# A change to a kernel

A Trainium2 kernel in raw Bass. Each change is traced through the code before it is run; then its result is given, and at the end why.

## The inputs

From the reference program:

~~~python
D_MODEL = 1024
BATCH = 1
SEQ = 512
DEPTH = 1
HEAD_DIM = 64
DIFF_HEADS = 8
DIFF_VDIM = 2 * HEAD_DIM
NSA_HEADS = 16
NSA_GROUPS = 4
NSA_HPG = NSA_HEADS // NSA_GROUPS
CMP_BLOCK = 32
CMP_STRIDE = 16
CMP_HIDDEN = 256
SEL_BLOCK = 64
SEL_TOP = 16
WINDOW = 512
FORCED_SCORE = 1e4
D_FF = 4 * D_MODEL
ROPE_THETA = 10000.0
EPS = 1e-6
Q_BLOCK = 128
DIFF_QK = DIFF_HEADS * 2 * HEAD_DIM
DIFF_V = DIFF_HEADS * DIFF_VDIM
NSA_Q = NSA_HEADS * HEAD_DIM
NSA_KV = NSA_GROUPS * HEAD_DIM
NSA_GATE = NSA_HEADS * 3
MERGE_GATE = 2 * D_MODEL
COLUMN_SPLITS = (DIFF_QK, DIFF_QK, DIFF_V, NSA_Q, NSA_KV, NSA_KV, NSA_KV, NSA_KV, NSA_KV, NSA_KV, NSA_GATE, MERGE_GATE)
D_IN = DIFF_QK * 2 + DIFF_V + NSA_Q + 6 * NSA_KV + NSA_GATE + MERGE_GATE
DEPTH_2 = 2
N_HEADS_A = D_MODEL // HEAD_DIM
WIDTH_A = N_HEADS_A * HEAD_DIM
N_Q_HEADS_B = D_MODEL // HEAD_DIM
N_KV_HEADS_B = 4
GROUP_B = N_Q_HEADS_B // N_KV_HEADS_B
WIDTH_B = N_Q_HEADS_B * HEAD_DIM
WINDOW_2 = 128
def setup_inputs(seed=0):
    out = dict(first_inputs(seed))
    for name, value in second_inputs(seed + 1).items():
        if name != "x":
            out[name + "_2"] = value
    return out
def setup_inputs(seed=0):
    import zlib
    import numpy as np
    out = dict(_drawn_inputs(seed))
    spreads = {}
    factors = {'ln_mix_g': 3.172,
     'diff_q_norm_g': 5.131,
     'diff_k_norm_g': 6.444,
     'diff_lambda_q1': 8.0,
     'diff_lambda_k2': 3.293,
     'diff_subln_g': 5.649,
     'nsa_q_norm_g': 8.0,
     'nsa_k_norm_g': 8.0,
     'cmp_pos_k': 8.0,
     'cmp_pos_v': 3.539,
     'ln_mlp_g': 3.121,
     'norm_a_g_2': 8.0,
     'b_forget_2': 8.0,
     'qnorm_a_g_2': 8.0,
     'knorm_a_g_2': 8.0,
     'kv_norm_g_2': 8.0,
     'knorm_b_g_2': 8.0,
     'norm_b_g_2': 8.0,
     'qnorm_b_g_2': 8.0,
     'sinks_2': 55.136}
    for name, (base, spread) in spreads.items():
        noise = np.random.default_rng([zlib.crc32(name.encode()), seed]).standard_normal(out[name].shape)
        drawn = base * np.exp(spread * noise) if base else spread * noise
        out[name] = __import__('jax').numpy.asarray(drawn.astype(out[name].dtype))
    for name, factor in factors.items():
        out[name] = (out[name] * factor).astype(out[name].dtype)
    return out
~~~

## The kernel

This version passes the check below. Parts that the changes do not touch are left out, as marked.

~~~python
import math
from contextlib import ExitStack
import concourse.bass as bass
import numpy as np
from concourse import mybir
F32 = mybir.dt.float32
F32R = mybir.dt.float32r
BF16 = mybir.dt.bfloat16
I32 = mybir.dt.int32
ALU = mybir.AluOpType
ACT = mybir.ActivationFunctionType
AX = mybir.AxisListType
P = 128
S = 512
NT = S // P
D = 1024
KT = D // P
HD = 64
# ... lines 19 to 26 left out
ROT2 = 16
# ... lines 28 to 37 left out
SETS = ("dq", "dk", "nq", "ks", "kw", "fq", "fk", "sk", "sq")
QUERY_SETS = ("dq", "nq", "fq", "sq")
W = 512
UK = 4
def plan():
    runs = {}
    runs["diff_in"] = (
        [(f"dq{i}", "w_in", DQ + W * i, 0, 2, "tok", "ht", ("norm", W * i, 8, "dq")) for i in range(2)]
        + [(f"dk{i}", "w_in", DK + W * i, 0, 2, "tok", "ht", ("norm", 1024 + W * i, 8, "dk")) for i in range(2)]
        + [(f"dv{i}", "w_in", DV + W * i, 0, 2, "tok", "ht", ("plain", 2048 + W * i)) for i in range(2)])
    runs["diff_side"] = [("mgate", "w_in", MG, 0, 4, "side", "ht", ("side",))]
    runs["nsa_in"] = (
        [(f"pd{i}", "w_proj_diff", W * i, 0, 2, "col", "ys", ("gate_mul", i)) for i in range(2)]
        + [("kc", "w_in", KC, 0, 2, "tok", "ht", ("plain", 1024))]
        + [(f"nq{i}", "w_in", NQ + W * i, 0, 2, "tok", "ht", ("norm", W * i, 8, "nq")) for i in range(2)]
# ... lines 53 to 55 left out
    runs["merge"] = (
        [(f"mg1{i}", "w_in", MG + D + W * i, 0, 2, "col", "ht", ("gate", i)) for i in range(2)]
        + [(f"pn{i}", "w_proj_nsa", W * i, 0, 2, "col", "ys", ("mix", i)) for i in range(2)])
    runs["merge"] += [(f"wo{i}", "w_out", W * i, 0, 2, "tok", "ht", ("residual", i)) for i in range(2)]
    half = FF // 2
    runs["mlp"] = sum([
        [(f"up{h}{i}", "w_mlp_up", half * h + W * i, 0, 2, "col", "ht", ("relu2", i)) for i in range(4)]
        + [(f"dn{h}{i}", "w_mlp_down", W * i, half * h, 4, "tok", "uu", ("residual", i)) for i in range(2)]
        for h in range(2)], [])
    runs["fox_in"] = (
        [("fq0", "w_in_a_2", FQ, 0, 2, "tok", "ht", ("norm", 0, 8, "fq")),
         ("fg", "w_in_a_2", FG, 0, 0, "narrow", "ht", ("narrow", 16)),
         ("fq1", "w_in_a_2", FQ + W, 0, 2, "tok", "ht", ("norm", W, 8, "fq"))]
        + [(f"fk{i}", "w_in_a_2", FK + W * i, 0, 2, "tok", "ht", ("norm", 1024 + W * i, 8, "fk")) for i in range(2)]
        + [(f"fv{i}", "w_in_a_2", FV + W * i, 0, 2, "tok", "ht", ("plain", 2048 + W * i)) for i in range(2)])
    runs["fox_side"] = [("fgate", "w_in_a_2", FGATE, 0, 4, "side", "ht", ("side",))]
    runs["fox_out"] = [(f"foa{i}", "w_out_a_2", W * i, 0, 2, "tok", "ht", ("residual", i)) for i in range(2)]
    runs["swa_in"] = (
        [("skv", "w_kv_2", 0, 0, 2, "tok", "ht", ("norm", 1024, 4, "sk"))]
        + [(f"sq{i}", "w_in_b_2", W * i, 0, 2, "tok", "ht", ("norm", W * i, 8, "sq")) for i in range(2)])
    runs["swa_side"] = [("sgate", "w_in_b_2", D, 0, 4, "side", "ht", ("side",))]
    runs["swa_out"] = [(f"sob{i}", "w_out_b_2", W * i, 0, 2, "tok", "ht", ("residual", i)) for i in range(2)]
    out, unit, group, normed, turned, relus, tables, freed = {}, 0, 0, 0, 0, 0, [], {"act": 0, "dve": 0}
    for name, groups in runs.items():
        out[name] = []
        for n, w, c, r, units, kind, src, then in groups:
# ... lines 82 to 87 left out
            out[name].append(dict(by=by, freed=freed.get(by), name=n, weight=w, col=c, row=r, units=units, kind=kind, src=src, then=then,
                                  unit=unit, group=group, normed=normed, rotated=rotated, turned=turned,
# ... lines 90 to 93 left out
            out[name][-1]["ln"] = (3 if n == "skv" else 4) if name in ("swa_in", "swa_side") else None
            out[name][-1]["late"] = LATE.get(name)
            relus += then[0] == "relu2"
            normed += then[0] == "norm"
# ... lines 98 to 101 left out
LATE = {"diff_in": 0, "diff_side": 0, "nsa_in": 0, "mlp": 1, "fox_in": 2, "fox_side": 2, "swa_in": 3, "swa_side": 3}
TURN_BACK = {"up00": 1, "fq0": 2, "skv": 3}
class Unit:
    def __init__(self, n, slot, half):
        self.n, self.slot, self.half = n, slot, half
# ... lines 107 to 110 left out
    def first(self):
        return isinstance(self.n, int) and self.n < 2
class Attention:
    def __init__(self, name, units, stage=0, banded=False, lead=0, run=None):
        self.sink = int(name == "swa")
        self.name, self.units, self.stage, self.banded = name, units, stage, banded
        self.is_diff, self.is_nsa, self.is_fox, self.is_swa = (name == x for x in ("diff", "nsa", "fox", "swa"))
# ... lines 118 to 126 left out
    def keys_of(self, m):
        return m // 2 if self.is_swa else m
# ... lines 129 to 140 left out
    def new_keys(self, m):
        return m % 2 == 0 if self.is_swa else True
# ... lines 143 to 177 left out
def program(nc, I, out):
    RUNS = plan()
    LAST = {a: [g for r in RUNS.values() for g in r if g["by"] == a][-1]["freed"] for a in ("act", "dve")}
    with ExitStack() as ctx:
        KB = 1024
        at = {"ht": 0, "raw": 32, "spl": 48, "qkv": 80, "mx": 128, "y": 144, "sc": 160}
        arena = ctx.enter_context(nc.sbuf_tensor("arena", [P, 188 * KB // 4], F32))
        base = nc.sbuf_base - 188 * KB
        def region(name, where, shape, dt=F32, plus=0):
            return nc.alloc_sbuf_tensor_at(name, [P, *shape], dt, offset=base + at[where] * KB + plus)
        def sb(name, shape, dt=F32):
            return ctx.enter_context(nc.sbuf_tensor(name, [P, *shape], dt))
        def sem(name):
            return ctx.enter_context(nc.semaphore(name))
        HT = region("ht", "ht", [2, KT, S], F32R)
        RAW = region("raw", "raw", [2, UK, W])
        SPL = region("spl", "spl", [2, 2, UK, W], F32R)
        PB = region("pb", "spl", [2, 2, 1280])
        QKV = region("qkv", "qkv", [NT, 3072])
        YS = region("ys", "qkv", [2, KT, S], F32R)
        GG = region("gg", "qkv", [KT, S], plus=32 * KB)
        UU = region("uu", "qkv", [2, 2 * KT, S], F32R)
        MX = region("mx", "mx", [KT, S])
        Y = region("y", "y", [KT, S])
        X = region("x_res", "y", [NT, D])
        XN = region("xn", "sc", [NT, D])
        SQ = region("sq", "sc", [NT, W])
        R2 = region("r2", "sc", [4, W], plus=8 * KB)
        STQ = region("stq", "sc", [2, NT, P])
        STV = region("stv", "sc", [2, NT, P], plus=4 * KB)
        QKT = region("qkt", "sc", [2, 2, 2, S], F32R, plus=8 * KB)
        PT = [region("pt0", "sc", [2, S], plus=24 * KB),
              region("pt1", "spl", [2, S], plus=28 * KB)]
        PTS = [region("pts0", "sc", [2, S], plus=24 * KB), region("pts1", "sc", [2, S])]
        CK = region("ck", "y", [2, S], BF16, plus=12 * KB)
        RB = {"diff": region("rbd", "sc", [S], plus=4 * KB)[:], "merge": region("rbm", "sc", [S], plus=20 * KB)[:],
              "fox": region("rbf", "y", [S], plus=14 * KB)[:], "swa": QKV[:, 3, 1536:1536 + S]}
        TH = region("th", "sc", [2, S], plus=4 * KB)
        YR = region("yr", "y", [2, S])
        TS = region("ts", "sc", [2, S])
        YD = {HI: 0, LO: D}
        PBS = {"diff": [region(f"pbd{i}", "y", [2, S], plus=4 * KB * (i + 1)) for i in range(3)],
               "fox": [region(f"pbf{i}", "y", [2, S], plus=4 * KB * i) for i in range(3)],
               "swa": [region(f"pbs{i}", "qkv", [2, S], plus=6 * KB + 12 * KB * i) for i in range(3)]}
        C3 = region("c3", "sc", [3, S], BF16, plus=8 * KB)
        CREM = region("crem", "sc", [2, S], plus=12 * KB)
        W1 = region("w1", "y", [16, CMP_HIDDEN])
        XK = region("xk", "sc", [16, GROUPS, N_CMP], plus=8 * KB)
        HID = region("hid", "sc", [2, GROUPS * N_CMP], plus=21 * KB)
        QC = region("qc", "y", [KT, S])
        CP = region("cp", "sc", [GROUPS, NT, 4, 32], plus=16 * KB)
        PC = region("pc", "sc", [GROUPS, S], plus=16 * KB)
# ... lines 230 to 237 left out
        LNR = region("lnr", "sc", [P], plus=20 * KB)
        LAMV = region("lamv", "sc", [4, HD], plus=27 * KB)
        SS, RT, XS = sb("ss", [NT * 8]), sb("rt", [NT * 8]), sb("xs", [4, NT])
        NM, LS, RR, RG = [sb(x, [2, 2, NT]) for x in ("nm", "ls", "rr", "rg")]
        NW = region("nw", "sc", [KT, 48], plus=16 * KB)
        NWS = region("nws", "qkv", [NT, 3072], F32R)
        NCM = region("ncm", "sc", [S], plus=18 * KB)
        W2S, POS = sb("w2s", [2, 2, HD]), sb("pos", [2, 16])
        COSC, SINC = sb("cosc", [HD // 2]), sb("sinc", [HD // 2])
        CTC = region("ctc", "sc", [2, HD], plus=22 * KB)
        CKR = region("ckr", "sc", [2, HD], plus=22 * KB + 512)
        KDC, CS = sb("kdc", [2, HD]), sb("cs", [4])
        SEL = region("sel", "sc", [GROUPS, P], plus=24 * KB)
        BLK = region("blk", "sc", [P], plus=26 * KB)
        KBD, VB = sb("kbd", [GROUPS, 2, 32]), sb("vb", [GROUPS, P])
        CMA, CMB, CM1 = sb("cma", [NT, 32]), sb("cmb", [NT, 32], BF16), sb("cm1", [NT])
        LC = region("lc", "sc", [4, GROUPS * NT * 4], plus=27 * KB)
# ... lines 255 to 257 left out
        FL = region("fl", "sc", [8, NT, 16], plus=24 * KB)
        CUM = region("cum", "sc", [S], plus=26 * KB)
        CZ = region("cz", "sc", [S], plus=22 * KB)
        ANG = region("ang", "sc", [4, NT, ROT2 // 2], plus=24 * KB)
        POSF = region("posf", "sc", [NT], plus=25 * KB)
        BF, SINK = sb("bf", [16]), sb("sink", [16])
        POSI, INV = sb("posi", [NT], I32), sb("inv", [ROT2 // 2])
# ... lines 265 to 269 left out
        ACC = {"mx": MX, "gg": GG}
# ... lines 271 to 274 left out
        n_sq, n_red, n_ms, n_rt, n_rs, n_qs, n_rot, n_qc, n_done, tab = [sem(x) for x in (
            "n_sq", "n_red", "n_ms", "n_rt", "n_rs", "n_qs", "n_rot", "n_qc", "n_done", "tab")]
# ... lines 277 to 289 left out
        A = {a.name: {k: sem(f"{a.name}_{k}") for k in (
            "stage", "vstage0", "vstage1", "tq", "tk", "th", "qt", "kt", "s", "mx", "e", "r", "scaled",
            "pt_tr", "pt_a", "pt_b", "v", "o") + ("rg",)} for a in (NSA,)}
        BESIDE = {k: sem(f"beside_{k}") for k in (
            "tq", "tk", "th", "qt", "kt", "s", "mx", "e", "r", "scaled", "pt_tr", "pt_a", "pt_b", "v", "o",
# ... lines 295 to 297 left out
        IN_DIFF = dict(tq=8, tk=8, th=16, qt=8, kt=8, s=64, mx=64, e=32, r=32, scaled=32, pt_tr=32, pt_a=32, pt_b=0,
                       v=32, o=8, tile=4, zed=8, tanh=8, kept=0, gated=0)
        IN_FOX = dict(tq=8, tk=8, th=16, qt=8, kt=8, s=64, mx=64, e=32, r=32, scaled=32, pt_tr=32, pt_a=32, pt_b=32,
                      v=32, o=8, tile=4, zed=8, tanh=8, kept=8, gated=8)
        d_less, d_gain, y_eps = sem("d_less"), sem("d_gain"), sem("y_eps")
        def need(a, k, n):
            return BESIDE[k], n + (0 if a.is_diff else IN_DIFF[k]) + (IN_FOX[k] if a.is_swa else 0)
# ... lines 305 to 329 left out
        NEXT_GROUP = [RUNS[r][0]["group"] for r in ("diff_in", "mlp", "fox_in", "swa_in")]
# ... lines 331 to 333 left out
            return 4 * (1 - SIDE[a.name]["group"] % 2) + 2 * (s % 2) + h
        def turn_bank(a, n):
            return 4 * (SIDE[a.name]["group"] % 2) + n
        PT_BANK, X_BANK, PV_BANK, SIDE_BANK = 0, 1, 2, 3
        def first_bank(a, m, i):
            return score_bank(a, 1, 0) if m and i else turn_bank(a, 2 * m + i)
        def side_bank(a, k):
            return score_bank(a, 1, 1) if k == 1 and a.lead == 2 else turn_bank(a, SIDE_BANK)
        def turned_at(a, m, i):
            if m < 2:
                return by_tile(PS[:, first_bank(a, m, i)])
            if a.is_diff:
                return by_tile(PS[:, turn_bank(a, X_BANK)])
            b = turn_bank(a, PT_BANK)
            return PS[:, b:b + 2, 256:512]
        def turned_to(a, m, slot, i, half):
            return by_tile(QKT[:, slot, i, half]) if m < 2 or a.is_diff else QKT[:, slot, i, half].rearrange("p (b n) -> p b n", b=2)
        def wide(x):
            return x.rearrange("p k (b n) -> p (k b) n", n=SIDE_W)
        def kept_output(m):
            return QKV[:, :, P * m:P * m + P]
        def diff_output(half, k):
            return NWS[:, :, YD[half] + P * k:YD[half] + P * k + P]
        def by_tile(x):
            return x.rearrange("p (t n) -> p t n", n=P)
        LAST_TWO = {k: RUNS[r][-2:] for r, k in (("merge", 1), ("mlp", 2), ("fox_out", 3))}
        def row_count(k):
            return x_rs, k + 1
        def row_kept(name):
            return r_kept, 1 + ("diff", "merge", "fox", "swa").index(name)
        def row_spread(name):
            return r_spread, 1 + ("diff", "merge", "fox", "swa").index(name)
        def row_bank(name):
            return 4 * (1 - RUNS["merge"][0]["group"] % 2) + 3 if name == "merge" else 4 * (SIDE[name]["group"] % 2) + 3
        def reach(eng, s, value):
            if not (isinstance(value, int) and value <= 0):
                eng.wait_ge(s, value)
        def over_units(eng, a, step):
# ... lines 372 to 381 left out
        def _(sp):
            def weights(groups, skip=0, only=None):
                units = [(g, u) for g in groups for u in range(g["units"])][skip:][:only]
                for g, u in units:
# ... lines 386 to 390 left out
                    src = src[r:r + UK * P, g["col"]:g["col"] + W].rearrange("(k p) n -> p k n", p=P)
                    sp.dma_start(RAW[:, n % 2], src).then_inc(raw_full[n % 2], 16)
            def narrow_weights(g, used=0):
# ... lines 394 to 396 left out
                src = I[g["weight"]][0][:, g["col"]:g["col"] + n].rearrange("(k p) n -> p k n", p=P)
                sp.dma_start(NW[:, :, 0:n], src).then_inc(nw_full, 16)
            def side_weights(a, j):
# ... lines 400 to 402 left out
                c = g["col"] + SIDE_W * j
# ... lines 404 to 412 left out
            def stage_units(a, pieces):
# ... lines 414 to 419 left out
                def v(m):
                    if not m.first():
# ... lines 422 to 453 left out
            sp.wait_ge(n_done, 8)
            sp.wait_ge(freed["act"], RUNS["nsa_in"][-1]["freed"])
            sp.wait_ge(q_s, GROUPS)
            def nsa_pieces(m):
                k = 1536 + 512 * m.slot + HD * (m.half // 2)
                src = QKV[:, :, bass.ds(k, HD)]
                return ([(STQ[:, 0], QKV[:, :, bass.ds(P * m.half, P)]),
                         (STQ[:, 1, :, 0:HD], src), (STQ[:, 1, :, HD:P], src)],
                        (STV[:, m.slot, :, 0:HD], QKV[:, :, bass.ds(k + 256, HD)]))
# ... lines 463 to 497 left out
            weights(RUNS["swa_in"])
# ... lines 499 to 501 left out
            first, second = RUNS["swa_out"]
            sp.wait_ge(freed["dve"], first["freed"])
            sp.dma_start(out[0][:, 0:W].rearrange("(t p) n -> p t n", p=P), X[:, :, 0:W]).then_inc(out_done, 16)
            for t in range(NT):
                sp.wait_ge(*((x_res, (NT - 1) * (TAIL - 1) + t + 1) if t < NT - 1 else (freed["dve"], second["freed"])))
                sp.dma_start(out[0][P * t:P * t + P, W:D], X[:, t, W:D]).then_inc(out_done, 16)
            sp.wait_ge(out_done, 16 * (NT + 1))
        @block.scalar
        def _(act):
# ... lines 511 to 530 left out
            def split_hi(n, hold=()):
# ... lines 532 to 540 left out
                if n in LN_OF_UNIT:
                    for k in range(UK):
                        kt = UK * (n - RUNS["swa_in"][0]["unit"]) % KT + k
# ... lines 544 to 551 left out
            def evict(g):
# ... lines 553 to 580 left out
                if then[0] in ("norm", "plain"):
                    k = g["late"]
                    act.wait_ge(*row_count(k))
                    for t in range(NT):
                        last = act.activation(QKV[:, t, then[1]:then[1] + W], PS[:, b0 + t], ACT.Copy,
# ... lines 586 to 600 left out
            def root(g):
                if g["then"][0] == "norm":
                    n, heads = g["normed"], g["then"][2]
                    act.wait_ge(n_ms, n + 1)
                    act.activation(RT[:, 0:NT * heads], SS[:, 0:NT * heads], ACT.Sqrt).then_inc(n_rt, 1)
            def run(groups, hold=(), primed=False, follow=False, first=None, at={}, between={}, norm=0):
                units = [(g, u) for g in groups for u in range(g["units"])]
# ... lines 608 to 612 left out
                if first:
                    first()
                for k, g in enumerate(groups):
                    if k in at:
                        at[k]()
                    if k:
                        evict(groups[k - 1])
                        if g["kind"] == "narrow" and g["then"][1] == 48:
                            narrow_out(g)
                        root(groups[k - 1])
                    for u in range(g["units"]):
                        ahead = norm and k == len(groups) - 1 and u == g["units"] - 2
                        if ahead:
                            first_half(norm, groups)
                        if g["unit"] + u + 2 < end:
                            split_hi(g["unit"] + u + 2)
                        if ahead:
                            second_squares(norm, g)
                        if u == 0 and k in between:
                            between[k]()
                if norm:
# ... lines 634 to 640 stand in the diff
                               scale=1.0 if k == 3 else LNG[:, k, kt:kt + 1]).then_inc(x_hi, 1)
            def norm_x():
                act.wait_ge(ln_in, 16 * 5 + 2)
                for kt in range(NT):
                    high_x(0, kt)
                split_hi(0)
                for kt in range(NT, KT):
                    high_x(0, kt)
                split_hi(1)
                for t in range(NT):
                    act.activation(XN[:, t], X[:, t], ACT.Square, accum_out=XS[:, 1, t:t + 1]).then_inc(x_sq, 1)
                act.wait_ge(x_ms, 1)
                act.activation(XS[:, 2], XS[:, 1], ACT.Sqrt).then_inc(x_rt, 1)
            def first_half(k, groups):
                act.wait_ge(freed["dve"], groups[-2]["freed"])
                for t in range(NT):
                    act.activation(XN[:, t, 0:W], X[:, t, 0:W], ACT.Square, accum_out=XS[:, 0, t:t + 1])
                act.wait_ge(unit_used, groups[-1]["unit"] + groups[-1]["units"] - 1)
                for kt in range(NT):
                    high_x(k, kt)
            def second_squares(k, g):
                for t in range(NT):
                    act.wait_ge(*((x_res, (NT - 1) * (k - 1) + t + 1) if t < NT - 1 else (freed["dve"], g["freed"])))
                    act.activation(XN[:, t, W:D], X[:, t, W:D], ACT.Square, accum_out=XS[:, 3, t:t + 1])\
# ... lines 665 to 671 left out
            def keep_row(name):
                act.wait_ge(*row_spread(name))
                if name == "diff":
                    act.wait_ge(n_done, RUNS["diff_in"][3]["normed"] + 1)
# ... lines 676 to 678 left out
            def attend(a):
                s = A[a.name]
                def exps(m, t):
                    idx = NT - 1 - t
                    if idx == 0 and not m.first():
                        act.wait_ge(s["pt_tr"], 4 * (m.n - 1))
                    w = a.width(t) + a.sink
                    for h in range(2):
                        act.wait_ge(s["mx"], 8 * m.n + 2 * idx + h + 1)
# ... lines 688 to 697 left out
                def high_qk(m, i):
                    act.wait_ge(s["tk" if i else "tq"], m.n + 1)
                    if i == 0 and not m.first():
# ... lines 701 to 726 left out
            def attend_beside(a):
                s, g = A[a.name], SIDE[a.name]
                def exps(n):
# ... lines 730 to 733 left out
                    for h in range(2):
                        act.wait_ge(*need(a, "mx", 2 * n + h + 1))
# ... lines 736 to 765 left out
                def high_y(m):
                    act.wait_ge(y_t, m + 1)
                    act.activation(diff_output(HI, m), by_tile(PS[:, turn_bank(a, X_BANK)]), ACT.Copy, scale=SUBG[:])\
                       .then_inc(y_hi, 1)
                def split(n):
                    for j, k in a.split_in(n):
                        u = g["unit"] + j
                        if k == 0:
                            act.wait_ge(raw_full[u % 2], 16 * (u // 2 + 1))
                            act.wait_ge(unit_used, u - 1)
                        eighth_hi(u, k)
                def gated_high(k):
                    act.wait_ge(*need(a, "gated", k + 1))
                    act.activation(HT[:, HI, k], MX[:, k], ACT.Copy).then_inc(y_hi, 1)
                if a.is_fox:
                    act.wait_ge(cum_out, 16)
# ... lines 782 to 787 stand in the diff
                    tanh(k)
                exps(0)
                for n in range(a.steps + 2):
                    m, i = divmod(n, NT)
                    if n + 1 < a.steps:
                        exps(n + 1)
                    if i == 1 and m:
                        keep(m - 1)
                    if 1 <= n <= a.steps:
                        turned(n - 1)
                        if a.turn_with(n - 1):
                            high(*a.turn_with(n - 1))
                    if a.is_diff and a.high_y_in(n) is not None:
                        high_y(a.high_y_in(n))
                    if i == 2 and a.tile_at(m - 1) is not None:
                        tanh(a.tile_at(m - 1))
# ... lines 804 to 877 left out
            run(RUNS["merge"], hold=[(A["nsa"]["pt_tr"], 4 * NSA.units)], follow=True, first=split_y,
# ... lines 879 to 888 left out
            run(RUNS["swa_in"], primed=True, follow=True, between={2: lambda: keep_row("swa")})
# ... lines 890 to 892 left out
        def _(dve):
# ... lines 894 to 916 left out
            def split_lo(n):
# ... lines 918 to 921 left out
                if n in LN_OF_UNIT:
                    for k in range(UK):
                        kt = UK * (n - RUNS["swa_in"][0]["unit"]) % KT + k
# ... lines 925 to 936 left out
            def make_tables(name):
                k = SETS.index(name)
                if name == "sk":
# ... lines 940 to 943 left out
                if name in ("sk", "sq"):
                    half, cos, sin = ROT2 // 2, ANG[:, 3], ANG[:, 2]
                rot = 2 * half
                def gains(a, b):
                    return g[:, a:b].unsqueeze(1).to_broadcast([P, NT, b - a])
                dve.tensor_tensor(c[:, :, 0:half], cos, gains(0, half), ALU.mult)
                dve.tensor_tensor(c[:, :, half:rot], cos, gains(half, rot), ALU.mult)
                if rot < HD:
                    dve.tensor_copy(c[:, :, rot:HD], gains(rot, HD))
                dve.scalar_tensor_tensor(s[:, :, 0:half], sin, -1.0, gains(half, rot), ALU.mult, ALU.mult)
                dve.tensor_tensor(s[:, :, half:rot], sin, gains(0, half), ALU.mult).then_inc(tab, 1)
            made = []
            def norm_one(g):
                if g["then"][0] != "norm":
                    return
                _, col, heads, name = g["then"]
                n = g["normed"]
                if g["rotated"] and name not in made:
                    made.append(name)
                    make_tables(name)
                q = QKV[:, :, col:col + HD * heads].rearrange("p t (h d) -> p t h d", d=HD)
                ss = SS[:, 0:NT * heads].rearrange("p (t h) -> p t h", t=NT)
                rt = RT[:, 0:NT * heads].rearrange("p (t h) -> p t h", t=NT)
                dve.wait_ge(n_sq, n + 1)
                dve.tensor_reduce(ss, SQ[:, :, 0:HD * heads].rearrange("p t (h d) -> p t h d", d=HD), AX.X, ALU.add)\
                   .then_inc(n_red, 1)
                dve.wait_ge(n_red, n + 1)
                dve.tensor_scalar(SS[:, 0:NT * heads], SS[:, 0:NT * heads], 1.0 / HD, EPS, ALU.mult, ALU.add)\
                   .then_inc(n_ms, 1)
                dve.wait_ge(n_rt, n + 1)
                dve.reciprocal(RT[:, 0:NT * heads], RT[:, 0:NT * heads]).then_inc(n_rs, 1)
                dve.wait_ge(n_rs, n + 1)
                for t in range(NT):
                    last = dve.tensor_tensor(q[:, t], q[:, t], rt[:, t].unsqueeze(2).to_broadcast([P, heads, HD]),
                                             ALU.mult)
                last.then_inc(n_qs, 1)
            def norm_two(g):
                if g["then"][0] != "norm":
                    return
                _, col, heads, name = g["then"]
                n, k, turned = g["normed"], SETS.index(name), g["turned"]
                q = QKV[:, :, col:col + HD * heads].rearrange("p t (h d) -> p t h d", d=HD)
                rot = SQ[:, :, 0:HD * heads].rearrange("p t (h d) -> p t h d", d=HD)
                dve.wait_ge(n_qs, n + 1)
                if not g["rotated"]:
                    for t in range(NT):
                        last = dve.tensor_tensor(q[:, t], q[:, t], GAIN[:, k].unsqueeze(1)
                                                 .to_broadcast([P, heads, HD]), ALU.mult)
                    last.then_inc(n_done, 1)
                    return
                dve.wait_ge(n_rot, turned + 1)
                dve.tensor_tensor(q, q, CT[:, k % 2].unsqueeze(2).to_broadcast([P, NT, heads, HD]), ALU.mult)\
                   .then_inc(n_qc, 1)
                dve.wait_ge(n_qc, turned + 1)
                r = ROT2 if name in ("sk", "sq") else HD
                dve.tensor_tensor(q[:, :, :, 0:r], q[:, :, :, 0:r], rot[:, :, :, 0:r], ALU.add).then_inc(n_done, 1)
            def evict(g):
                then, b0 = g["then"], 4 * (g["group"] % 2)
                if then[0] == "relu2":
                    k0, n = 4 * then[1], 4 * g["relus"]
                    for b in range(4):
                        if b < 3:
# ... lines 1006 to 1037 left out
                elif then[0] == "residual":
                    x = X[:, :, W * then[1]:W * then[1] + W]
# ... lines 1040 to 1051 left out
            def run(groups, primed=False, follow=False, first=None, at={}, between={}, norm=0):
                units = [(g, u) for g in groups for u in range(g["units"])]
# ... lines 1054 to 1058 left out
                if first:
                    first()
                for k, g in enumerate(groups):
                    if k in at:
                        at[k]()
                    if k:
                        evict(groups[k - 1])
                        norm_one(groups[k - 1])
                    for u in range(g["units"]):
                        ahead = 0 < norm < TAIL and k == len(groups) - 1 and u == g["units"] - 2
                        if ahead:
                            for kt in range(NT):
                                low_x(norm, kt)
                        if g["unit"] + u + 2 < end:
                            split_lo(g["unit"] + u + 2)
                        if ahead:
                            second_sums(norm, g)
                        if k and u == 0:
                            norm_two(groups[k - 1])
                        if u == 0 and k in between:
                            between[k]()
                    if k and not g["units"]:
                        norm_two(groups[k - 1])
                if norm == TAIL:
                    second_sums(norm, groups[-1])
                elif norm:
# ... lines 1085 to 1092 stand in the diff
                                         HT[:, HI, kt].bitcast(F32), ALU.mult, ALU.subtract).then_inc(x_lo, 1)
            def norm_x():
                for kt in range(NT):
                    low_x(0, kt)
                split_lo(0)
                for kt in range(NT, KT):
                    low_x(0, kt)
                split_lo(1)
                dve.wait_ge(x_sq, NT)
                dve.tensor_scalar(XS[:, 1], XS[:, 1], 1.0 / D, EPS, ALU.mult, ALU.add).then_inc(x_ms, 1)
                dve.wait_ge(x_rt, 1)
                dve.reciprocal(RST[:, 0], XS[:, 2]).then_inc(x_rs, 1)
            def second_sums(k, g):
                for t in range(NT):
                    dve.wait_ge(*((x_part, (NT - 1) * (k - 1) + t + 1) if t < NT - 1
                                  else (unit_used, g["unit"] + g["units"])))
                    x, new = X[:, t, W:D], PS[:, 4 * (g["group"] % 2) + t]
# ... lines 1110 to 1127 left out
            def attend(a):
                s = A[a.name]
                def maxima(m, t):
                    idx = NT - 1 - t
                    w = a.width(t)
                    for h in range(2):
# ... lines 1134 to 1136 left out
                        dve.tensor_reduce(top, bank[:, 0:w], AX.X, ALU.max, negate=True).then_inc(s["mx"], 1)
# ... lines 1138 to 1192 left out
            def attend_beside(a):
                s, g, place = A[a.name], SIDE[a.name], TURNS[a.name]
                def maxima(n):
# ... lines 1196 to 1198 left out
                    for h in range(2):
                        bank = PS[:, score_bank(a, n, h)]
                        dve.wait_ge(*need(a, "s", 2 * n + h + 1))
                        if a.is_swa:
# ... lines 1203 to 1205 left out
                        dve.tensor_reduce(NM[:, m % 2, h, t:t + 1], bank[:, 0:w + a.sink], AX.X, ALU.max, negate=True)\
                           .then_inc(s["mx"], 1)
# ... lines 1208 to 1245 left out
                    else:
                        dve.wait_ge(*need(a, "tile", k // 2 + 1))
                    dve.tensor_tensor(MX[:, k], PS[:, side_bank(a, k)], RB[a.name], ALU.mult).then_inc(s["zed"], 1)
                def gate(k):
                    if a.is_diff:
                        return
                    dve.wait_ge(*need(a, "tanh", k + 1))
                    dve.scalar_tensor_tensor(MX[:, k], TH[:, k % 2], 1.0, MX[:, k], ALU.add, ALU.mult)\
                       .then_inc(s["kept"], 1)
                def gated(k):
                    dve.wait_ge(*need(a, "o", k + 1))
                    dve.wait_ge(*need(a, "kept", k + 1))
                    dve.scalar_tensor_tensor(by_tile(MX[:, k]), kept_output(k), 0.5, by_tile(MX[:, k]), ALU.mult, ALU.mult)\
                       .then_inc(s["gated"], 1)
                def gated_low(k):
                    dve.wait_ge(y_hi, (2 if a.is_fox else 3) * KT + k + 1)
# ... lines 1262 to 1271 stand in the diff
                norms(0)
                for n in range(a.steps + 2):
                    m, i = divmod(n, NT)
                    if i == 0 and a.tile_at(m - 1) is not None:
                        scaled_tile(a.tile_at(m - 1))
                    if i == 3 and a.tile_at(m - 1) is not None:
                        gate(a.tile_at(m - 1))
                    if n + 1 < a.steps:
                        maxima(n + 1)
                    if a.is_diff and n < a.steps:
                        difference(n)
                    if not a.is_diff and 1 <= n <= a.steps:
                        turned(n - 1)
                    if n + 1 < a.steps:
                        norms(n + 1)
                    if 1 <= n and a.turn_with(n - 1):
                        low(*a.turn_with(n - 1))
                    if a.is_diff:
                        if a.high_y_in(n) is not None:
                            low_y(a.high_y_in(n))
# ... lines 1292 to 1458 left out
            run(RUNS["merge"], follow=True, first=split_y, norm=1)
# ... lines 1460 to 1465 left out
            run(RUNS["swa_in"], primed=True, follow=True)
# ... lines 1467 to 1469 left out
        def _(pool):
# ... lines 1471 to 1516 left out
            with nc.allow_non_contiguous_dma(reason="gains, one per partition"):
                small.append((POSI[:], I["positions_2"].rearrange("(t p) -> p t", p=P)))
                small.append((SUBG[:], I["diff_subln_g"].rearrange("a p -> p a")))
                for i, nm in enumerate("kv"):
                    for a in range(2):
                        small.append((POS[HD * a:HD * a + HD, i],
                                      I[f"cmp_pos_{nm}"][0].rearrange("(k a) d -> a d k", a=2)[a]))
                for dst, src in small:
                    pool.dma_start(dst, src).then_inc(loads, 16)
            assert len(small) == N_LOADS
            def norm_parts(g):
                if g["then"][0] == "mix":
                    pool.wait_ge(freed["dve"], g["freed"])
                    for k in range(4 * g["then"][1], 4 * g["then"][1] + 4):
                        pool.tensor_tensor(GG[:, k], GG[:, k], MX[:, k], ALU.add).then_inc(g_add, 1)
                if g["then"][0] != "norm":
                    return
                _, col, heads, name = g["then"]
                n, k, w = g["normed"], SETS.index(name), HD * heads
                half = ROT2 // 2 if name in ("sk", "sq") else HD // 2
                pool.wait_ge(freed["act"], g["freed"])
                if n:
                    pool.wait_ge(n_done, n)
                pool.tensor_tensor(SQ[:, :, 0:w], QKV[:, :, col:col + w], QKV[:, :, col:col + w], ALU.mult)\
                    .then_inc(n_sq, 1)
                q = QKV[:, :, col:col + w].rearrange("p t (h d) -> p t h d", d=HD)
                rot = SQ[:, :, 0:w].rearrange("p t (h d) -> p t h d", d=HD)
                if not g["rotated"]:
                    return
                pool.wait_ge(n_qs, n + 1)
                pool.wait_ge(tab, g["table"])
                for a, b in ((0, half), (half, 0)):
                    last = pool.tensor_tensor(rot[:, :, :, a:a + half], q[:, :, :, b:b + half],
                                              ST[:, k % 2, :, a:a + half].unsqueeze(2)
                                              .to_broadcast([P, NT, heads, half]), ALU.mult)
                last.then_inc(n_rot, 1)
            def run(groups):
                for g in groups:
                    norm_parts(g)
            def attend(a):
# ... lines 1557 to 1573 left out
            def attend_beside(a):
# ... lines 1575 to 1579 left out
                def root(m):
                    pool.wait_ge(y_mean, m + 1)
                    ss = SS[:, NT * m:NT * m + NT]
                    pool.tensor_scalar(ss, ss, EPS * P, None, ALU.add).then_inc(y_eps, 1)
                    pool.wait_ge(y_eps, m + 1)
                    pool.tensor_tensor(RT[:, NT * m:NT * m + NT], ss, MINUS_HALF[:].to_broadcast([P, NT]), ALU.pow)\
                        .then_inc(y_rt, 1)
# ... lines 1587 to 1589 left out
                for n in range(a.steps):
# ... lines 1591 to 1594 left out
                    if a.is_diff:
# ... lines 1596 to 1602 left out
                        if a.root_after(n) is not None:
                            root(a.root_after(n))
# ... lines 1605 to 1609 left out
                if a.is_diff:
                    root(KT - 2)
                    square(KT - 1)
                    root(KT - 1)
# ... lines 1614 to 1634 left out
            run(RUNS["swa_in"])
            attend_beside(SWA)
        @block.tensor
        def _(pe):
# ... lines 1639 to 1707 left out
            def run(groups, norm=0, at={}, between={}):
                for n, g in enumerate(groups):
# ... lines 1710 to 1714 left out
                    for u in range(g["units"]):
                        if norm and g is groups[-1] and u == g["units"] - 1:
# ... lines 1717 to 1723 left out
            def banks_left(a):
                s = A[a.name]
                pe.wait_ge(s["e"], 4 * a.units)
                pe.wait_ge(s["mx"], 8 * a.units)
# ... lines 1728 to 1730 left out
            def tokens_across(i):
# ... lines 1732 to 1735 left out
                for g in range(GROUPS):
                    b = c_bank(6 if i else 4) + g
                    src = QKV[:, :, 1024 + 256 * i + HD * g:1024 + 256 * i + HD * g + HD]
# ... lines 1739 to 1771 left out
            def compressed_branch():
                pe.wait_ge(n_done, RUNS["nsa_in"][4]["normed"] + 1)
                for k in TURN_ORDER:
# ... lines 1775 to 1780 left out
                    for t in range(NT):
                        last = pe.transpose(PS[:, k, P * t:P * t + P], QKV[:, t, P * k:P * k + P], IDF[:])
# ... lines 1783 to 1830 left out
            def turn_x(k, kts):
                first, second = LAST_TWO[k]
                pe.wait_ge(freed["dve"], (first if kts[0] == 0 else second)["freed"])
# ... lines 1834 to 1935 left out
            def attend_beside(a):
# ... lines 1937 to 1965 left out
                def add_mask(n, mask, col, last):
                    for j in range(2):
                        for h in range(2):
                            r = slice(HD * h, HD * h + HD)
                            done = pe.matmul(PS[:, score_bank(a, n, h), col:col + P], ID64[r, j], mask[r, j], start=False,
# ... lines 1971 to 2018 left out
                def values_of(n):
# ... lines 2020 to 2024 left out
                    if n == 0:
                        pe.wait_ge(*need(a, "qt", 2))
                    if i == 0 and m:
                        pe.wait_ge(*need(a, "o", m))
                    blocks = range(a.first_key(t), t + 1)
                    for j in blocks:
                        o = P * (j - blocks[0])
                        if a.is_diff:
                            v = 2048 + P * m
                            last = pe.matmul(PS[:, turn_bank(a, PV_BANK), P * t:P * t + P], PTS[0][:, n % 2, o:o + P],
                                             QKV[:, j, v:v + P], start=(j == 0), stop=(j == t), skip_group_check=True)
                            continue
                        for h in range(2):
                            v = 2048 + P * m + HD * h if a.is_fox else 1280 + HD * (m // 2)
                            last = pe.matmul(PS[HD * h:HD * h + HD, turn_bank(a, PV_BANK), P * t:P * t + P],
                                             QKV[:, j, v:v + HD], PTS[h][:, n % 2, o:o + P],
                                             start=(j == blocks[0]), stop=(j == t), skip_group_check=True)
                    last.then_inc(s["v"], 1)
                def turn(m, i):
                    for t in range(NT):
                        bank, col = (first_bank(a, m, i), P * t) if m < 2 else (turn_bank(a, X_BANK), P * t) if a.is_diff \
                            else (turn_bank(a, PT_BANK + t // 2), 256 + P * (t % 2))
                        if i == 0 or not a.is_swa:
                            c = 1024 * i + P * m
                            last = pe.transpose(PS[:, bank, col:col + P], QKV[:, t, c:c + P], IDF[:])
                            continue
                        k = QKV[:, t, 1024 + HD * a.keys_of(m):1024 + HD * a.keys_of(m) + HD]
                        pe.transpose(PS[0:HD, bank, col:col + P], k, IDF[:])
                        last = pe.matmul(PS[HD:P, bank, col:col + P], k, IDF[:], start=True, stop=True,
                                         skip_group_check=True)
                    last.then_inc(s["tk" if i else "tq"], 1)
                def side(k, first, end):
                    n, cols = g["unit"] + k // 2, slice(P * (k % 2), P * (k % 2) + P)
                    for kt in range(first, end):
                        if kt % 4 == 0:
                            pe.wait_ge(lo_done, 2 * n + kt // 4 + 1)
                        for j, (x, y) in enumerate(((HI, HI), (HI, LO), (LO, HI))):
                            last = pe.matmul(PS[:, side_bank(a, k)], wide(SPL[:, n % 2, x])[:, kt, cols],
# ... lines 2063 to 2074 left out
                pe.wait_ge(n_done, last_in[{"diff": 3, "fox": 4, "swa": 1}[a.name]]["normed"] + 1)
# ... lines 2076 to 2132 left out
            run(RUNS["swa_in"], between={(2, 0): lambda: spread_row("swa")})
            attend_beside(SWA)
            run(RUNS["swa_out"], norm=TAIL)
def constants():
    half = HD // 2
# ... lines 2138 to 2150 left out
    inv2 = (np.float32(500000.0) ** (-np.arange(0, ROT2, 2, dtype=np.float32) / np.float32(ROT2)))[None, :]
    return {"inv_freq_2": inv2.astype(np.float32), "cos_table": by_tile(np.cos(ang)), "sin_table": by_tile(np.sin(ang)),
            "cmp_cos": np.cos(cang), "cmp_sin": np.sin(cang), "cmp_sel": sel.reshape(GROUPS * N_CMP, GROUPS, P),
            "cmp_block": block, "cmp_mask": np.where(seen, 0.0, MASKED).astype(np.float32),
# ... lines 2155 to 2160 left out
    I = {name: nc.dram_tensor(name, a.shape, mybir.dt.from_np(a.dtype), kind="ExternalInput").ap()
         for name, a in arrays.items()}
# ... lines 2163 to 2165 left out
~~~

## The check

Each version is built for the chip and then run in the instruction-level simulator with its race detector on. The run must end, and the outputs must be finite and agree with the reference within bounds. A version can fail by a data race, a semaphore race, a deadlock, NaN or inf, wrong values, a read of memory that it has not written, or a refusal by the build. The simulator fills memory that was never written with NaN and refuses most reads of bytes that still belong to an earlier tile. The race detector takes semaphore waits and drains, with what follows from them, as order. Queue order serves between TensorE's matmuls and transposes, except in the row-tile case below; on another engine it does not order a compute instruction's write after an earlier compute instruction's read, whatever the distance. It also counts as data races, when nothing orders them, two engines on one PSUM bank and 32-partition quadrant, reads included; two matmuls from different row tiles of one tiling mode into one bank and quadrant; and two Pool instructions in which different Q7 cores both read or both write the same 16 partitions, the cores being counted from each operand's start partition. A wait on an engine's compute instruction covers its earlier compute instructions. Most reads of SBUF or PSUM bytes last written under another tensor's name are refused, padding included.

## Change 1, to the kernel above

~~~diff
--- before.py
+++ after.py
@@ -634,7 +634,8 @@
                     second_half(norm)
                 else:
                     evict(groups[-1])
-                    root(groups[-1])
+                    if groups[-1]["name"] != "sq1":
+                        root(groups[-1])
             def high_x(k, kt):
                 act.wait_ge(x_tr, KT * k + kt + 1)
                 act.activation(HT[:, HI, kt], PS[:, bank_of(k, kt)], ACT.Copy,
@@ -782,6 +783,8 @@
                     act.wait_ge(x_parked, 16)
                 for m, i in a.first_turns()[:3]:
                     high(m, i)
+                if a.is_swa:
+                    root(RUNS["swa_in"][-1])
                 for m, i in a.first_turns()[3:]:
                     high(m, i)
                 for k in range(a.lead):
@@ -1085,8 +1088,9 @@
                     second_half(norm)
                 else:
                     evict(groups[-1])
-                    norm_one(groups[-1])
-                    norm_two(groups[-1])
+                    if groups[-1]["name"] != "sq1":
+                        norm_one(groups[-1])
+                        norm_two(groups[-1])
             def low_x(k, kt):
                 dve.wait_ge(x_hi, KT * k + kt + 1)
                 dve.scalar_tensor_tensor(HT[:, LO, kt], PS[:, bank_of(k, kt)], 1.0 if k == 3 else LNG[:, k, kt:kt + 1],
@@ -1262,10 +1266,14 @@
                     dve.tensor_tensor(HT[:, LO, k], MX[:, k], HT[:, HI, k].bitcast(F32), ALU.subtract).then_inc(y_lo, 1)
                 for m, i in a.first_turns()[:3]:
                     low(m, i)
+                if a.is_swa:
+                    norm_one(RUNS["swa_in"][-1])
                 for k in range(a.lead):
                     scaled_tile(k)
                 for m, i in a.first_turns()[3:]:
                     low(m, i)
+                if a.is_swa:
+                    norm_two(RUNS["swa_in"][-1])
                 maxima(0)
                 for k in range(a.lead):
                     gate(k)
~~~

### Trace

1. The diff, in order.
- ACT `run`: `root(groups[-1])` is skipped when the last group is `sq1`. It touches RT, SS, n_ms and n_rt.
- ACT `attend_beside`: for swa, `root(RUNS["swa_in"][-1])` follows the first three `high` calls and precedes the remaining highs and `tanh(k)` for the lead.
- DVE `run`: `norm_one` and `norm_two` are skipped for `sq1`. They touch SS, RT, QKV, SQ, n_red, n_ms, n_rs, n_qs, n_qc and n_done.
- DVE `attend_beside`: for swa, `norm_one(sq1)` follows three lows, then come `scaled_tile(k)` for the lead, the other lows, `norm_two(sq1)` and `maxima(0)`.
- Pool and PE are unchanged.

2. Are all calls still made once? The plan gives `swa_in` = skv, sq0, sq1. In `run`, k=1 handles skv and k=2 handles sq0. The tail handles sq1 and now only evicts it. `attend_beside` for swa supplies one root, one norm_one and one norm_two. Increment totals of n_ms, n_rt, n_qs, n_done and n_red are unchanged, and their order by group is too.

3. Does the new order close a wait cycle? ACT issues highs 0 to 2, each waiting on PE's `tq` or `tk`. PE's printed gate is `pe.wait_ge(n_done, last_in[{... "swa": 1}[a.name]]["normed"] + 1)`. If `last_in` is the run's group list, index 1 is sq0. DVE raises sq0's n_done through `norm_two(groups[k - 1])` at k=2, u=0, inside `run`, so PE's first turns need nothing of sq1. DVE lows follow the highs. Then DVE `norm_one` waits `n_sq`, raised by Pool after `pool.wait_ge(freed["act"], g["freed"])`; ACT's evict of sq1 remains in `run`. DVE raises n_ms, ACT's root is reached after its three highs, and n_rt returns to DVE. No cycle there.

4. Does Pool still match? `norm_parts(sq1)` squares into SQ, waits n_qs, then writes `rot`, and `last.then_inc(n_rot, 1)`. DVE's norm_two waits n_rot. It needs nothing from later DVE work, so it finishes. The SQ square read by tensor_reduce is complete before Pool rewrites SQ, since n_qs follows n_red on DVE.

5. scaled_tile waits on `tile`, from PE's side products. Those need lo_done and the side weights. A PE wait on sq1's n_done before the first side product would hang this version, since norm_two now comes after scaled_tile. The printed gate names sq0 only. The remaining lines of the PE block are left out, so nothing more can be said.

6. Do PE's later transposes read sq1's q columns (m = 4 to 7) before norm_two finishes? The columns are 512 to 1023 of QKV. norm_two is still issued before `maxima(0)`, so any PE instruction ordered by an `mx` value of the main loop, or by a low issued after it, is ordered after norm_two. Turns for m=4 belong to late steps. The exact waits in `turn`'s caller are left out, but the cover by DVE's count is preserved.

7. Which bytes does the postponed norm hold now? `SQ = region("sq", "sc", [NT, W])` occupies sc+0 to sc+8 KB: t=0 at 0 to 2 KB, t=1 at 2 to 4, t=2 at 4 to 6, t=3 at 6 to 8. QKT is at sc+8 to sc+24 KB, so highs and lows into it do not meet SQ. PTS[0] is at sc+24 to 28 KB. PTS[1] is at sc+0 to 4 KB, and its writes come after maxima(0), hence after norm_two on DVE. `TH = region("th", "sc", [2, S], plus=4 * KB)` is at sc+4 to 8 KB: TH[:,0] lies exactly on SQ[:,2] and TH[:,1] on SQ[:,3].

8. Who writes TH, and what orders it? `gate(k)` reads `TH[:, k % 2]` for every non-diff attention, after `need(a, "tanh", k + 1)`. ACT's `tanh(k)` for `range(a.lead)` therefore writes it, taking the value that `scaled_tile(k)` left in MX[:, k], which DVE signals with `.then_inc(s["zed"], 1)`. The body of tanh is left out. Its input needs zed; nothing printed suggests a wait on n_done or n_rot.

9. Old order: DVE did norm_two(sq1) in `run`, then lows, then scaled_tile. zed(1) covered every earlier DVE instruction, the add `q + rot` that reads SQ included, and that add had waited n_rot. TH was safe.

10. New order, k=0. DVE: norm_one raises n_qs, then scaled_tile(0) raises zed. Pool, woken by n_qs, writes `rot[:, :, :, a:a + half]` with half = 8, so dims 0 to 15 of each of 8 heads for t = 0 to 3, into SQ. ACT passes zed(1), with root already done, and tanh(0) writes 512 floats at sc+4 KB, covering the rot bytes of t=2. DVE's norm_two then reads `rot[:, :, :, 0:r]` with r = 16 for t=2 also. Between ACT's write and Pool's write no semaphore stands: zed follows n_qs, not n_rot. Between ACT's write and DVE's later read nothing stands either, as norm_two comes after the zed increment. For k=1 the same holds with SQ[:,3].

11. Could the remaining highs on ACT order it? Those in `first_turns()[3:]` are paired with lows issued before norm_two, so they imply nothing about it. With shared keys (`new_keys(m)` true only for even m) that list may even be empty. ACT's root waits only on n_ms, earlier still.

12. Does the overlap need lead above 0 for swa? With lead = 0 the first scaled_tile would come in the loop, after norm_two, and TH would be safe. SWA's construction is left out. `side_bank` tests `a.lead == 2`, which shows leads of that size in use; swa has free first turns, so a nonzero lead is likely.

13. Other new neighbours: scaled_tile writes MX and reads PSUM and `QKV[:, 3, 1536:2048]`, away from q columns 0 to 1023. norm_two reads CT and QKV, not MX. The root's SS and RT are touched by the Pool roots only in diff. All operands are the same as before, so legality is unchanged.

14. Weighing: counts and waits balance, and a hang is only possible through unseen PE lines. The ranked fault is ACT's lead tanh write to TH over SQ's rot bytes, which Pool writes and DVE reads with no ordering. The detector should report it on any schedule if swa's lead is nonzero. Wrong values would be secondary. The forecast is a data race.

Verdict before the run: it fails with a data race (chance of passing: 25 in 100).

### Result

The version failed with a data race.

~~~text
RaceCondition: Single-core race (core 0)
WRITE(th_74) without proper synchronization with prior op WRITE(sq_61) which is Pool instruction #451, but this WRITE is only synchronized with Pool instructions through #450.
Prior Instruction I-6533 :  PL TensorTensor wait:S[tab]>=7 out=[dt.float32@sq_61_set:[[2048, 128], [64, 32], [1, 8]]] in=[dt.float32@qkv_53_set+520:[[12288, 128], [3072, 4], [64, 8], [1, 8]], dt.float32@st_set:[[512, 128], [64, 4], [0, 8], [1, 8]]] op=AluOpType.mult 
Current Instruction I-2474 : ACT Activation wait:S[beside_kept]>=7 out=[dt.float32@th_74_set:[[1024, 128], [1, 512]]] in=[dt.float32@mx_57_set:[[4096, 128], [1, 512]], 0, 0.5, 0] func=ActivationFunctionType.Tanh  update:S[beside_tanh]++1
~~~

## Trying a fix

Step 10 found this: ACT's lead Tanh into `th_74` lacks order after Pool instruction #451, sq1's rot write into `sq_61` (input offset 520 = 512 + 8). `norm_two` must precede `scaled_tile`, so that `zed` covers `n_rot` and the add's read.

~~~diff
--- before.py
+++ after.py
@@ -1269,10 +1269,9 @@
                 if a.is_swa:
                     norm_one(RUNS["swa_in"][-1])
+                    norm_two(RUNS["swa_in"][-1])
                 for k in range(a.lead):
                     scaled_tile(k)
                 for m, i in a.first_turns()[3:]:
                     low(m, i)
-                if a.is_swa:
-                    norm_two(RUNS["swa_in"][-1])
                 maxima(0)
                 for k in range(a.lead):
~~~

`norm_two` waits for Pool's `n_rot` and issues its add before any `zed`, so both lead tanh writes follow every use of SQ. Pool needs only `n_qs` and earlier counts, so no wait cycle appears. Totals and group order stay the same, and the norm still follows the first three lows. The remaining risk is an unseen wait or a reader of sq1's columns that relied on the old place in `run`. Chance of passing: 84 in 100.

The patched version passed the check.

The pass confirms that finishing sq1's `norm_two` before swa's `scaled_tile` cures the race; it was not run on a chip. It does not confirm "must precede": an ACT wait on sq1's `n_done` before the lead `tanh` would likely serve too. "Both lead tanh writes" guesses at the left-out lead. Sq1's norm stays behind three lows, but DVE now waits for Pool's rot writes before it issues `scaled_tile` and any remaining lows.

## Why change 1 failed

The deciding rule, as the detector applies it, is that a write to shared bytes must be ordered after the prior write and the prior read of them, whatever tensor names they carry. Before change 1, DVE finished sq1's `norm_two` inside `run`, so its later `zed` carried that order to ACT. The Trainium skill's architecture overview says that engines run in parallel and that unsynchronized access is a real hazard. A chip could therefore feed tanh values into q or rot values into the gate.

The trace in hindsight. The forecast of a data race was right. Step 10 decided it, and steps 7 and 8 supplied the overlap.

The result supports step 12's guess about `lead`: ACT's write reads `mx` and stores to `th` at offset 0, as a lead tanh does. It also bears out step 8's reading of the unprinted `tanh` body, in which nothing reaches n_rot. The patched run does not test step 5's doubt about an unseen PE wait, because `norm_two` now comes before `scaled_tile`. Change 1's own run speaks against it: the run reached the lead tanh, which by step 8's reading needs the `zed` of `scaled_tile(0)`, and `norm_two` came only after that. Steps 3, 5, 6, 8, 11 and 12 rested on left-out lines. The later DVE read and the TH[:,1] pair are not in the message, and no run tested them apart.

To carry over. When a change postpones work past an instruction whose semaphore releases another engine, list the scratch bytes that the postponed work still holds. Check whether the released engine writes any region aliased to them, or reads one that the postponed work writes.
